# A change to a kernel

A Trainium2 kernel in raw Bass. Each change is traced through the code before it is run; then its result is given, and at the end why.

## The inputs

From the reference program:

~~~python
D_MODEL = 1024
BATCH = 1
SEQ = 2048
DEPTH = 1
HEAD_DIM = 64
ATTN_WIDTH = D_MODEL // 2
N_HEADS = ATTN_WIDTH // HEAD_DIM
N_KV_HEADS = 2
KV_GROUP = N_HEADS // N_KV_HEADS
KV_WIDTH = N_KV_HEADS * HEAD_DIM
WINDOW = 128
ATTN_BLOCK = 128
ROPE_THETA = 10000.0
NEG_INF = -1e30
LRU_WIDTH = D_MODEL - ATTN_WIDTH
LRU_BLOCKS = 8
LRU_BLOCK_DIM = LRU_WIDTH // LRU_BLOCKS
CONV_WIDTH = 4
LRU_C = 8.0
MIX_WIDTH = ATTN_WIDTH + LRU_WIDTH
IN_WIDTH = ATTN_WIDTH + 2 * KV_WIDTH + 2 * LRU_WIDTH
N_EXPERTS = 64
TOP_K = 8
N_GROUPS = 8
TOPK_GROUPS = 4
D_EXPERT = D_MODEL // 4
ROUTED_SCALE = 2.5
MOE_BLOCK = 128
ALPHA = (2.0 * DEPTH) ** 0.25
BETA = (8.0 * DEPTH) ** -0.25
NORM_EPS = 1e-5
kernel_name = "hymba_swa_rglru_moe_deepnorm"
_drawn_inputs = setup_inputs
def setup_inputs(seed: int = 0) -> dict:
    key = jax.random.key(seed)
    ks = jax.random.split(key, 32)
    L = DEPTH
    f32 = jnp.float32
    def nrm(k, shape, scale):
        return jax.random.normal(k, shape, f32) * scale
    u = jax.random.uniform(ks[8], (L, LRU_WIDTH), f32, minval=0.9, maxval=0.999)
    s = u ** (1.0 / LRU_C)
    lam = jnp.log(s) - jnp.log1p(-s)
    return {
        "x": nrm(ks[0], (BATCH, SEQ, D_MODEL), 1.0),
        "w_in": nrm(ks[1], (L, D_MODEL, IN_WIDTH), D_MODEL ** -0.5),
        "conv_w": nrm(ks[2], (L, CONV_WIDTH, LRU_WIDTH), CONV_WIDTH ** -0.5),
        "conv_b": nrm(ks[3], (L, LRU_WIDTH), 0.02),
        "w_rg": nrm(ks[4], (L, LRU_BLOCKS, LRU_BLOCK_DIM, LRU_BLOCK_DIM), LRU_BLOCK_DIM ** -0.5),
        "b_rg": nrm(ks[5], (L, LRU_WIDTH), 0.02),
        "w_ig": nrm(ks[6], (L, LRU_BLOCKS, LRU_BLOCK_DIM, LRU_BLOCK_DIM), LRU_BLOCK_DIM ** -0.5),
        "b_ig": nrm(ks[7], (L, LRU_WIDTH), 0.02),
        "lam": lam,
        "sinks": nrm(ks[9], (L, N_HEADS), 0.5),
        "g_attn": 1.0 + nrm(ks[10], (L, ATTN_WIDTH), 0.02),
        "g_lru": 1.0 + nrm(ks[11], (L, LRU_WIDTH), 0.02),
        "w_out": nrm(ks[12], (L, MIX_WIDTH, D_MODEL), MIX_WIDTH ** -0.5 * BETA),
        "ln1_g": 1.0 + nrm(ks[13], (L, D_MODEL), 0.02),
        "ln1_b": nrm(ks[14], (L, D_MODEL), 0.02),
        "w_router": nrm(ks[15], (L, D_MODEL, N_EXPERTS), D_MODEL ** -0.5),
        "e_bias": nrm(ks[16], (L, N_EXPERTS), 0.01),
        "w_gate": nrm(ks[17], (L, N_EXPERTS, D_MODEL, D_EXPERT), D_MODEL ** -0.5),
        "w_up": nrm(ks[18], (L, N_EXPERTS, D_MODEL, D_EXPERT), D_MODEL ** -0.5),
        "w_down": nrm(ks[19], (L, N_EXPERTS, D_EXPERT, D_MODEL), D_EXPERT ** -0.5 * BETA),
        "ws_gate": nrm(ks[20], (L, D_MODEL, D_EXPERT), D_MODEL ** -0.5),
        "ws_up": nrm(ks[21], (L, D_MODEL, D_EXPERT), D_MODEL ** -0.5),
        "ws_down": nrm(ks[22], (L, D_EXPERT, D_MODEL), D_EXPERT ** -0.5 * BETA),
        "ln2_g": 1.0 + nrm(ks[23], (L, D_MODEL), 0.02),
        "ln2_b": nrm(ks[24], (L, D_MODEL), 0.02),
    }
def setup_inputs(seed=0):
    import zlib
    import numpy as np
    out = dict(_drawn_inputs(seed))
    spreads = {}
    factors = {'b_rg': 4.924, 'b_ig': 4.215, 'sinks': 4.88, 'ln2_g': 2.912, 'ln2_b': 2.849}
    for name, (base, spread) in spreads.items():
        noise = np.random.default_rng([zlib.crc32(name.encode()), seed]).standard_normal(out[name].shape)
        drawn = base * np.exp(spread * noise) if base else spread * noise
        out[name] = __import__('jax').numpy.asarray(drawn.astype(out[name].dtype))
    for name, factor in factors.items():
        out[name] = (out[name] * factor).astype(out[name].dtype)
    return out
~~~

## The kernel

This version passes the check below. Parts that the changes do not touch are left out, as marked.

~~~python
from contextlib import ExitStack
import numpy as np
import concourse.bass as bass
from concourse import mybir
P = 128
D = 1024
SEQ = 2048
TILES = SEQ // P
KC = D // P
HD = 64
HEADS = 8
KVH = 2
ATT = 512
LRU = 512
LC = LRU // P
# ... lines 16 to 18 left out
GROUP = 4
GT = GROUP * P
# ... lines 21 to 24 left out
EG_SIZE = EXPERTS // EGROUPS
# ... lines 26 to 48 left out
    def __init__(self, sem, per_turn, lead=0):
        self.sem, self.per_turn, self.lead = sem, per_turn, lead
    def wait(self, eng, turn, count):
        eng.wait_ge(self.sem, turn * self.per_turn + (count + self.lead))
def carry_wait(eng, passed):
    eng.sem_inc(passed, 1)
class Bank:
    def __init__(self, ctx, nc, name, shape, uses, sem, lead=0):
        self.tile = ctx.enter_context(nc.psum_tensor(name, shape, F))
        self.full = Marks(sem(name + "_full").sem, uses, lead)
        self.done = Marks(sem(name + "_done").sem, uses, lead)
    def wait_free(self, eng, turn, use):
        self.done.wait(eng, turn, use)
    def wait_full(self, eng, turn, use):
        self.full.wait(eng, turn, use + 1)
    def wait_done(self, eng, turn, use):
        self.done.wait(eng, turn, use + 1)
def numbered(names, banks):
    return {n: (banks[i % len(banks)], i // len(banks)) for i, n in enumerate(names)}
def bcast(ap, axis, n):
    pairs = [list(x) for x in ap.ap]
    pairs.insert(axis, [0, n])
    return bass.AP(tensor=ap.tensor, offset=ap.offset, ap=pairs)
def mixer(nc, passed, x, w_in, conv_w, conv_b, w_rg, b_rg, w_ig, b_ig, lam, sinks, g_attn, g_lru,
          ident_h, cos_h, sin_h, mask_h, maskf_h, mixed, ssa, ssl):
    spent = []
    with ExitStack() as ctx:
        def sb(name, shape, dt=F):
            return ctx.enter_context(nc.sbuf_tensor(name, shape, dt))
        def sem(name, per_turn=1):
            spent.append(nc.alloc_semaphore(name=name))
            return Marks(spent[-1], per_turn)
        win = sb("win", [P, KC, IN_W])
        xs = [sb(f"xs{i}", [P, D]) for i in range(GROUP)]
        xT = sb("xT", [P, KC, GT])
# ... lines 84 to 88 left out
        A2 = sb("A2", [P, LC, GT])
        wr = sb("wr", [P, LC, P])
        wi = sb("wi", [P, LC, P])
        ident = sb("ident", [P, P])
        cos = sb("cos", [P, TILES, HD // 2])
        sin = sb("sin", [P, TILES, HD // 2])
        nsin = sb("nsin", [P, TILES, HD // 2])
        low = sb("low", [P, P], I32)
        keep = sb("keep", [P, 2, P])
        cw = sb("cw", [P, TAPS, LC])
        vecs = sb("vecs", [P, 6, LC])
        cb, brg, big, lamc, gat, glr = (vecs[:, i, :] for i in range(6))
        sp = sb("sp", [P, 8, LC])
        nsink = sb("nsink", [P, HEADS])
        first = sb("first", [P, GROUPS])
        tiny = sb("tiny", [P, 1])
        ones = sb("ones", [P, 1])
        carry = sb("carry", [P, LC])
        R0 = sb("R0", [P, 10, HD])
        R1 = sb("R1", [P, 10, HD])
        QK = sb("QK", [P, 5, 2, HD])
        qT = sb("qT", [P, 4, P])
        kT = sb("kT", [P, GROUP + 1, P])
        V = sb("V", [P, GROUP + 1, P])
        S = sb("S", [P, HEADS, P])
        Pr = sb("Pr", [P, HEADS, P])
        PTc = sb("PTc", [P, HEADS, P])
# ... lines 116 to 123 stand in the diff
        for c in range(LC):
            p_uses += [f"rg{c}", f"ig{c}"]
# ... lines 126 to 139 stand in the diff
        T = numbered(t_uses, psT)
        U = numbered(p_uses, psP)
        consts_in = sem("consts_in", 0)
# ... lines 143 to 150 left out
        conv = sem("conv", 4 * LC)
        halo = sem("halo")
        ix_s = sem("ix_s")
        lexp = sem("lexp", 3 * LC)
# ... lines 155 to 157 left out
        scan_s = sem("scan_s", LC)
        carry_s = sem("carry_s")
        lr_s = sem("lr_s", LC)
        lrsq_s = sem("lrsq_s", LC)
# ... lines 162 to 167 left out
        mx_s = sem("mx_s", GROUP)
        nm_s = sem("nm_s", GROUP)
        ds_s = sem("ds_s", GROUP)
# ... lines 171 to 179 stand in the diff
            w_v = w_in[0].rearrange("(k p) n -> p k n", p=P)
            sp_.dma_start(ident[:], ident_h).then_inc(ident_lam_in.sem, 16)
            for t in range(GROUP):
                sp_.dma_start(xs[t][:], x[0, t * P:(t + 1) * P, :]).then_inc(x_in[t].sem, 16)
            sp_.dma_start(win[:, :, XR_COL:YG_COL], w_v[:, :, XR_COL:YG_COL]).then_inc(wxr_in.sem, 16)
            with nc.allow_non_contiguous_dma("small constants"):
                sp_.dma_start(cos[:], cos_h.rearrange("(n p) d -> p n d", p=P)).then_inc(consts_in.sem, 16)
                sp_.dma_start(sin[:], sin_h.rearrange("(n p) d -> p n d", p=P)).then_inc(consts_in.sem, 16)
# ... lines 188 to 195 stand in the diff
                    wv = w_[0].rearrange("(c h) i j -> h i c j", h=2)
                    for h in range(2):
                        sp_.dma_start(t_[h * HD:(h + 1) * HD, :, h * HD:(h + 1) * HD], wv[h]).then_inc(consts_in.sem, 16)
            sp_.wait_ge(consts_in.sem, 16 * N_CONST + 32)
            sp_.dma_start(win[:, :, :XR_COL], w_v[:, :, :XR_COL]).then_inc(wqkv_in.sem, 16)
            sp_.dma_start(win[:, :, YG_COL:], w_v[:, :, YG_COL:]).then_inc(wyg_in.sem, 16)
            for t in range(GROUP):
                sp_.wait_ge(psT[t % 2].full.sem, t // 2 + 1)
                sp_.dma_start(xs[t][:], x[0, GT + t * P:GT + (t + 1) * P, :]).then_inc(x_in[t].sem, 16)
            def load_x(t, g):
                b, u = T[f"x{t}"]
                b.wait_full(sp_, g, u)
                carry_wait(sp_, passed)
                with sp_.If(g < GROUPS - 1):
                    row = nc.s_assert_within(((g + 2) & (GROUPS - 1)) * GT + t * P, 0, SEQ - P,
                                             skip_runtime_bounds_check_because="the group's number is masked")
                    sp_.dma_start(xs[t][:], x[0, bass.ds(row, P), :]).then_inc(x_in[t].sem, 16)
# ... lines 213 to 220 stand in the diff
            with sp_.Fori(0, GROUPS) as g:
                for t in range(GROUP - 1):
                    store_attention(t, g)
                load_x(0, g)
                load_x(1, g)
                lrT_s.wait(sp_, g, 1)
                carry_wait(sp_, passed)
                for t in range(GROUP):
                    sp_.dma_start(mixed[bass.ds(g * GROUP + t, 1), :, 4:8, :].rearrange("a p k t -> p (a k) t"),
# ... lines 230 to 233 left out
            lru_out.wait(sp_, GROUPS, 0)
            att_out[0].wait(sp_, GROUPS, 0)
            att_out[1].wait(sp_, GROUPS, 0)
        @block.gpsimd
        def _(pool):
# ... lines 239 to 242 left out
            nc.gpsimd.memset(V[:, 0, :], 0.0).then_inc(ring.sem, 1)
            nc.gpsimd.memset(carry[:], 0.0).then_inc(carry_s.sem, 1)
            nc.gpsimd.memset(XR[:, :, 0:TAPS - 1], 0.0).then_inc(halo.sem, 1)
            nc.gpsimd.memset(tiny[:], 1e-30).then_inc(zeroed.sem, 1)
# ... lines 247 to 257 stand in the diff
                    carry_wait(pool, passed)
                    nc.gpsimd.tensor_tensor(A2[:, 0, :], A2[:, 0, :], A2[:, c, :], ALU.add).then_inc(lrsum_s.sem, 1)
                b, u = U[f"pv{GROUP-1}"]
# ... lines 261 to 266 stand in the diff
                act.dma_start(lamc, lam[0].rearrange("(c p) -> p c", p=P)).then_inc(ident_lam_in.sem, 16)
            act.wait_ge(ident_lam_in.sem, 32)
            nc.scalar.activation(sp[:, 0, :], lamc, ACT.Abs).then_inc(setup_act.sem, 1)
# ... lines 270 to 275 left out
            def evac_x(t, g):
                b, u = T[f"x{t}"]
                b.wait_full(act, g, u)
                nc.scalar.activation(xT[:, :, t * P:(t + 1) * P], b.tile[:], ACT.Copy).then_inc(b.done.sem, 1)
            def evac_qk(t, g):
                b, u = T[f"qk{t}"]
# ... lines 282 to 285 left out
                nc.scalar.activation(kT[:, t + 1, :], b.tile[:, 4, :], ACT.Copy).then_inc(b.done.sem, 1)
            def gelu(c, g):
                b, u = U[f"yg{c}"]
                b.wait_full(act, g, u)
                nc.scalar.activation(XC[:, c, :], b.tile[:], ACT.Gelu_apprx_tanh).then_inc(b.done.sem, 1)
            def prev_scores(t, g, halves=range(2)):
                for r in halves:
                    psS.full.wait(act, g, 2 * t + r + 1)
                    carry_wait(act, passed)
                    bias = first[:, bass.ds(g, 1)] if t == 0 else 0.0
                    nc.scalar.activation(heads_of[r], psS.tile[:, :, :, 0:P],
                                         ACT.Identity, bias=bias).then_inc(prev_s.sem, 1)
            def exps(t, g):
                ds_s.wait(act, g, t + 1)
                b, u = T[f"p{t-1}"] if t else T[f"p{GROUP-1}"]
                if t:
                    b.wait_full(act, g, u)
                nc.scalar.activation(es, ds, ACT.Exp)
                for h in range(HEADS):
                    e = nc.scalar.activation(Pr[:, h, :], S[:, h, :], ACT.Exp, scale=HD ** -0.5,
                                             bias=nm[:, h:h + 1], accum_out=den[:, h:h + 1])
# ... lines 307 to 316 stand in the diff
            for t in range(GROUP):
                act.wait_ge(psT[t % 2].full.sem, t // 2 + 1)
                nc.scalar.activation(xT[:, :, t * P:(t + 1) * P], psT[t % 2].tile[:], ACT.Copy).then_inc(psT[t % 2].done.sem, 1)
            with act.Fori(0, GROUPS) as g:
                halo.wait(act, g, 1)
                for c in range(LC):
                    b, u = U[f"xr{c}"]
                    b.wait_full(act, g, u)
                    nc.scalar.activation(XR[:, c, TAPS - 1:], b.tile[:], ACT.Copy).then_inc(b.done.sem, 1)
                act.wait_ge(consts_in.sem, 16 * N_CONST + 32)
                lr_s.wait(act, g, 0)
                for c in range(LC):
                    for name, dst, bias in (("rg", RG, brg), ("ig", IG, big)):
                        b, u = U[f"{name}{c}"]
                        b.wait_full(act, g, u)
                        nc.scalar.activation(dst[:, c, :], b.tile[:], ACT.Sigmoid,
                                             bias=bias[:, c:c + 1]).then_inc(b.done.sem, 1)
# ... lines 334 to 339 left out
                b, u = U["ssq"]
                act.wait_ge(setup_dve.sem, 4)
                for c in range(LC):
                    b, u = U[f"rg{c}"]
                    b.wait_done(act, g, u)
                    nc.scalar.activation(A[:, c, :], RG[:, c, :], ACT.Exp, scale=sp[:, 5, c:c + 1]).then_inc(lexp.sem, 1)
                    nc.scalar.activation(A2[:, c, :], RG[:, c, :], ACT.Exp, scale=sp[:, 6, c:c + 1]).then_inc(lexp.sem, 1)
                    nc.scalar.activation(RG[:, c, :], RG[:, c, :], ACT.Tanh, scale=sp[:, 7, c:c + 1]).then_inc(lexp.sem, 1)
                exps(0, g)
                for t in range(1, GROUP):
# ... lines 350 to 353 left out
                    if t == 1:
                        q1_s.wait(act, g, 1)
                        nc.scalar.activation(A2[:], A2[:], ACT.Sqrt, bias=tiny[:]).then_inc(sqrt_s.sem, 1)
                    exps(t, g)
                    square_o(t - 1, g)
                for c in range(LC - 1):
                    lr_square(c, g)
# ... lines 361 to 369 stand in the diff
            nc.vector.tensor_scalar(nsin[:], sin[:], -1.0, None, ALU.mult).then_inc(setup_dve.sem, 1)
            dve.wait_ge(setup_act.sem, 4)
            nc.vector.tensor_tensor(sp[:, 4, :], sp[:, 2, :], sp[:, 3, :], ALU.add).then_inc(setup_dve.sem, 1)
# ... lines 373 to 378 left out
            def rope_part(part, t, g):
                name, lo, nh = (("q", 0, HEADS), ("kv", HEADS, KVH))[part]
                b, u = U[f"{name}{t}"]
                n = g * GROUP + t
                v = b.tile[:, 0:nh * HD].rearrange("p (h s d) -> p h s d", h=nh, s=2)
                c1 = cos[:, bass.ds(n, 1), :]
                s1 = sin[:, bass.ds(n, 1), :]
                s2 = nsin[:, bass.ds(n, 1), :]
# ... lines 387 to 389 left out
                for s in range(2):
                    nc.vector.tensor_tensor(r0[:, :, s, :], v[:, :, s, :], c1.to_broadcast([P, nh, HD // 2]), ALU.mult)
                nc.vector.tensor_tensor(r1[:, :, 0, :], v[:, :, 1, :], s2.to_broadcast([P, nh, HD // 2]), ALU.mult)
                last = nc.vector.tensor_tensor(r1[:, :, 1, :], v[:, :, 0, :], s1.to_broadcast([P, nh, HD // 2]), ALU.mult)
                if part:
                    if t == GROUP - 1:
                        ring.wait(dve, g, 2)
                    last = nc.vector.tensor_copy(V[:, t + 1, :], b.tile[:, P:2 * P])
                last.then_inc(b.done.sem, 1)
# ... lines 399 to 413 left out
            def current(t, g, r):
                prev_s.wait(dve, g, 2 * t + r + 1)
                carry_wait(dve, passed)
                nc.vector.copy_predicated(heads_of[r], bcast(bcast(low[:], 1, 2), 1, KVH),
                                          psS.tile[:, :, :, P:2 * P]).then_inc(psS.done.sem, 1)
            def scores_max(t, g):
                psS.done.wait(dve, g, 2 * t + 2)
                nc.vector.tensor_reduce(mx, S[:], AX.X, ALU.max).then_inc(mx_s.sem, 1)
                mx_s.wait(dve, g, t + 1)
                exp_s.wait(dve, g, t)
                nc.vector.scalar_tensor_tensor(out=nm, in0=mx, scalar=-HD ** -0.5, in1=nsink[:],
                                               op0=ALU.mult, op1=ALU.min).then_inc(nm_s.sem, 1)
                nm_s.wait(dve, g, t + 1)
                nc.vector.tensor_tensor(ds, nm, nsink[:], ALU.subtract).then_inc(ds_s.sem, 1)
            def denominators(t, g):
                exp_s.wait(dve, g, t + 1)
# ... lines 430 to 435 stand in the diff
                nc.vector.tensor_tensor(PTc[:], b.tile[:], bcast(keep[:, 0, :], 1, HEADS), ALU.mult)
                nc.vector.tensor_tensor(PTp[:], b.tile[:], bcast(keep[:, 1, :], 1, HEADS), ALU.mult).then_inc(b.done.sem, 1)
# ... lines 438 to 456 stand in the diff
                for c in range(LC):
                    b, u = U[f"xr{c}"]
                    b.wait_done(dve, g, u)
                    nc.vector.tensor_scalar(XC[:, c, :], XR[:, c, 0:GT], cw[:, 0, c:c + 1], cb[:, c:c + 1],
# ... lines 461 to 465 left out
                conv.wait(dve, g, 4 * LC)
                nc.vector.tensor_copy(XR[:, :, 0:TAPS - 1], XR[:, :, GT:GT + TAPS - 1]).then_inc(halo.sem, 1)
                rope(0, g)
                for c in range(LC):
                    b, u = U[f"ig{c}"]
# ... lines 471 to 476 left out
                lexp.wait(dve, g, 3 * LC)
                nc.vector.scalar_tensor_tensor(out=A2[:], in0=A2[:], scalar=1.0, in1=RG[:],
                                               op0=ALU.add, op1=ALU.mult).then_inc(q1_s.sem, 1)
# ... lines 480 to 492 stand in the diff
                    evac_o(t - 1, g)
                    if t == 1:
                        sqrt_s.wait(dve, g, 1)
                        ix_s.wait(dve, g, 1)
                        nc.vector.tensor_tensor(IG[:], IG[:], A2[:], ALU.mult).then_inc(b_s.sem, 1)
                    if t == 2:
                        b_s.wait(dve, g, 1)
                        carry_s.wait(dve, g, 1)
                        for c in range(LC):
                            nc.vector.tensor_tensor_scan(out=RG[:, c, :], data0=A[:, c, :], data1=IG[:, c, :],
                                                         initial=carry[:, c:c + 1], op0=ALU.mult, op1=ALU.add).then_inc(scan_s.sem, 1)
                scan_s.wait(dve, g, LC)
                nc.vector.tensor_copy(carry[:], RG[:, :, GT - 1]).then_inc(carry_s.sem, 1)
                def gate(c):
# ... lines 507 to 516 stand in the diff
                lrsq_s.wait(dve, g, LC)
# ... lines 518 to 525 stand in the diff
            def project_T(name, col, g, ks=range(KC)):
                b, u = U[name]
                if ks[0] == 0:
# ... lines 529 to 531 left out
                if ks[-1] == KC - 1:
                    m.then_inc(b.full.sem, 1)
            def qkv(part, t, g, ks=range(KC)):
                name, col, n = (("q", Q_COL, ATT), ("kv", KV_COL, 2 * P))[part]
                b, u = U[f"{name}{t}"]
# ... lines 537 to 541 left out
                if ks[-1] == KC - 1:
                    m.then_inc(b.full.sem, 1)
            def turn_qk(t, g):
                b, u = T[f"qk{t}"]
                rope_s.wait(pe, g, t + 1)
                b.wait_free(pe, g, u)
                for c in range(5):
                    m = nc.tensor.transpose(b.tile[:, c, :], QK[:, c, :, :].rearrange("p j d -> p (j d)"), ident[:])
                m.then_inc(b.full.sem, 1)
            def scores(t, g, halves):
                b, u = T[f"qk{t}"]
# ... lines 553 to 555 left out
                for r in halves:
                    psS.wait_free(pe, g, 2 * t + r)
                    for i in range(2):
                        for j in range(KVH):
                            m = nc.tensor.matmul(psS.tile[:, j, i, :], qT[j * HD:(j + 1) * HD, 2 * r + i, :],
                                                 kT[j * HD:(j + 1) * HD, t:t + 2, :].rearrange("p a b -> p (a b)"),
                                                 start=True, stop=True)
# ... lines 563 to 569 stand in the diff
                m.then_inc(b.full.sem, 1)
            def pv(t, g):
                bt, ut = T[f"p{t}"]
                bt.wait_done(pe, g, ut)
                b, u = U[f"pv{t}"]
# ... lines 575 to 593 stand in the diff
                    m = nc.tensor.transpose(b.tile[:, k, :], xs[t][:, k * P:(k + 1) * P], ident[:])
                m.then_inc(b.full.sem, 1)
            def next_x(t, g):
                b, u = T[f"x{t}"]
# ... lines 598 to 600 left out
            for t in range(GROUP):
                pe.wait_ge(x_in[t].sem, 16)
                if t >= 2:
                    pe.wait_ge(psT[t % 2].done.sem, t // 2)
                turn_x(t, psT[t % 2])
            for b in psT:
                pe.wait_ge(b.done.sem, GROUP // 2)
            with pe.Fori(0, GROUPS) as g:
                psT[0].done.wait(pe, g, 0)
                psT[1].done.wait(pe, g, -1)
                pe.wait_ge(wxr_in.sem, 16)
                for c in range(LC):
                    project_T(f"xr{c}", XR_COL + c * P, g)
                pe.wait_ge(wqkv_in.sem, 16)
                qkv(0, 0, g)
                qkv(1, 0, g)
                pe.wait_ge(consts_in.sem, 16 * N_CONST + 32)
                for c in range(LC):
                    conv.wait(pe, g, 4 * (c + 1))
                    for name, w in (("rg", wr), ("ig", wi)):
                        b, u = U[f"{name}{c}"]
                        b.wait_free(pe, g, u)
                        nc.tensor.matmul(b.tile[:], w[:, c, :], XC[:, c, :], start=True, stop=True).then_inc(b.full.sem, 1)
# ... lines 624 to 632 left out
                for t in range(1, GROUP):
                    for n, ks in enumerate((early, late)):
                        if t < GROUP - 1:
                            qkv(0, t + 1, g, ks)
                        else:
# ... lines 638 to 645 stand in the diff
                    if t < GROUP - 1:
# ... lines 647 to 653 stand in the diff
                for t in range(1, GROUP):
                    next_x(t, g)
                b, u = U["ssq"]
                lrsum_s.wait(pe, g, 2)
                lrsq_s.wait(pe, g, LC)
# ... lines 659 to 668 stand in the diff
        self.n, self.turn, self.slot = turn * 2 + k, turn + k // 2, k % 2
    def next(self):
        return Step(self.turn, 1) if self.slot == 0 else Step(self.turn, 2)
    def wait(self, eng, sem, behind=0, per=1, of=None):
        eng.wait_ge(sem, (self.n + 1 - behind) * per + ((of - per) if of else 0))
# ... lines 674 to 680 left out
def two_deep(eng, steps, head, tail):
# ... lines 682 to 694 left out
    last = steps // 2 - 1
# ... lines 696 to 708 left out
def output_and_route(nc, passed, x, w_out, ln1_g, ln1_b, w_router, e_bias, ident_h, before_h, mixed, ssa, ssl,
                     htab, hT_d, mask, cum, raw_gu, prefetch, row_out, hT_out, spent):
    with ExitStack() as ctx:
        def sb(name, shape, dt=F):
            return ctx.enter_context(nc.sbuf_tensor(name, shape, dt))
        def ps(name, shape):
            return ctx.enter_context(nc.psum_tensor(name, shape, F))
        def sem(name):
            return ctx.enter_context(nc.semaphore(name))
        wo = raw_gu[:].rearrange("p s k n -> p (s k n)").rearrange("p (k n) -> p k n", n=D)
# ... lines 719 to 721 left out
        ident = sb("ident2", [P, P])
        before = sb("before", [P, EGROUPS, EGROUPS])
# ... lines 724 to 760 left out
        psT = ps("psT_2", [P, KC, P])
        psR = ps("psR", [P, 512])
        consts_in = sem("consts2_in")
        wo_in = [sem(f"wo_in{i}") for i in range(KC // 2)]
# ... lines 765 to 787 left out
        wt_s = sem("wt_s")
        TOPK_STEPS = 15
        block = ctx.enter_context(nc.Block())
# ... lines 791 to 798 stand in the diff
                load_wo(h)
            sp.dma_start(xt[0][:], x[0, 0:P, :]).then_inc(xt_in[0], 16)
            sp.dma_start(mT[1][:], mixed[1]).then_inc(mixed_in[1], 16)
            sp.dma_start(xt[1][:], x[0, P:2 * P, :]).then_inc(xt_in[1], 16)
            def stores(s):
                s.wait(sp, w_s)
                carry_wait(sp, passed)
                sp.dma_start(htab[bass.ds(s.n * P, P), :], row[s.slot][:]).then_inc(row_out[s.slot], 16)
                s.wait(sp, hT_s)
                carry_wait(sp, passed)
                sp.dma_start(hT_d[bass.ds(s.n, 1)].rearrange("a p k t -> p (a k) t"),
                             hT[s.slot][:]).then_inc(hT_out[s.slot], 16)
            def loads(s):
                s.wait(sp, mlo_s)
                carry_wait(sp, passed)
                sp.dma_start(mT[s.slot][:], mixed[bass.ds(s.n + 2, 1)].rearrange("a p k t -> p (a k) t")).then_inc(mixed_in[s.slot], 16)
                s.wait(sp, xa_s)
                carry_wait(sp, passed)
                sp.dma_start(xt[s.slot][:], x[0, bass.ds((s.n + 2) * P, P), :]).then_inc(xt_in[s.slot], 16)
# ... lines 818 to 821 left out
        def _(pool):
# ... lines 823 to 827 left out
            def rsqrt(s):
                s.wait(pool, stat_s, per=3)
                carry_wait(pool, passed)
# ... lines 831 to 833 left out
            def low(s):
                s.wait(pool, mhi_s)
                carry_wait(pool, passed)
# ... lines 837 to 839 left out
        def _(act):
            with nc.allow_non_contiguous_dma("small constants"):
                act.dma_start(wr[:], w_router[0].rearrange("(k p) n -> p k n", p=P)).then_inc(consts_in, 16)
                act.dma_start(ident[:], ident_h).then_inc(consts_in, 16)
                act.dma_start(before[:], bcast(before_h, 0, P)).then_inc(consts_in, 16)
                act.dma_start(gain[:], bcast(ln1_g[0], 0, P)).then_inc(consts_in, 16)
                act.dma_start(bias[:], bcast(ln1_b[0], 0, P)).then_inc(consts_in, 16)
                act.dma_start(ebias[:], bcast(e_bias[0], 0, P)).then_inc(consts_in, 16)
            act.wait_ge(consts_set, 3)
            nc.scalar.activation(rms[:, 0, :], ssa, ACT.Sqrt, scale=1.0 / ATT, bias=eps[:]).then_inc(consts_set, 1)
            nc.scalar.activation(rms[:, 1, :], ssl, ACT.Sqrt, scale=1.0 / LRU, bias=eps[:]).then_inc(consts_set, 1)
            def high(s):
                s.wait_slot(act, mixed_in, per=16)
                if not isinstance(s.n, int) or s.n >= 2:
# ... lines 854 to 860 stand in the diff
            def head(s):
                if not (isinstance(s.n, int) and s.n == TILES - 1):
                    high(s.next())
# ... lines 864 to 869 left out
            def turned(s):
                s.wait(act, hTps_s)
                act.wait_ge(hT_out[s.slot], 16 * s.turn)
                nc.scalar.activation(hT[s.slot][:], psT[:], ACT.Copy).then_inc(hT_s, 1)
# ... lines 874 to 879 left out
        def _(dve):
# ... lines 881 to 883 left out
            for c in range(KC):
                dve.wait_ge(wohi_s, c + 1)
                nc.vector.tensor_tensor(wo_lo[:, c, :], wo[:, c, :], wo_hi[:, c, :], ALU.subtract).then_inc(wolo_s, 1)
            dve.wait_ge(consts_in, 16 * 6)
            def head(s):
# ... lines 889 to 903 left out
                carry_wait(dve, passed)
# ... lines 905 to 916 left out
            def chain(s, done):
                def link(ins):
# ... lines 919 to 921 left out
                    dve.wait_ge(topk_s, s.n * TOPK_STEPS + done)
                    return done
                return link
            def group_best(s):
# ... lines 926 to 928 left out
                carry_wait(dve, passed)
                for e in range(EGROUPS):
                    last = nc.vector.max(g8[:, e, :], sel[:, e * EG_SIZE:(e + 1) * EG_SIZE])
# ... lines 932 to 941 left out
            def choose(s):
# ... lines 943 to 952 left out
                carry_wait(dve, passed)
                link(nc.vector.max(top[:], msel[:]))
                carry_wait(dve, passed)
# ... lines 956 to 958 left out
                nc.vector.tensor_tensor(cum[:, bass.ds(s.n + 1, 1), :].rearrange("p a e -> p (a e)"),
                                        cum[:, bass.ds(s.n, 1), :].rearrange("p a e -> p (a e)"), m, ALU.add).then_inc(wt_s, 1)
# ... lines 961 to 970 left out
        def _(pe):
# ... lines 972 to 990 left out
            def turn(s):
                pe.wait_ge(consts_in, 16 * 6)
# ... lines 993 to 1004 left out
def place_rows(nc, ident_h, tri_h, token_h, blockno_h, mask, cum, dpf, dbf, tv, table, n_turns,
               shared_in, raw_gu, raw_d, s_gu, s_d, prefetch, row_out, hT_out):
    with ExitStack() as ctx:
        def sb(name, shape, dt=F):
            return ctx.enter_context(nc.sbuf_tensor(name, shape, dt))
# ... lines 1010 to 1014 left out
        ident = sb("ident3", [P, P])
# ... lines 1016 to 1038 left out
        consts_in = ctx.enter_context(nc.semaphore("consts3_in"))
# ... lines 1040 to 1056 left out
        def _(sp):
            sp.dma_start(trif[:], tri_h).then_inc(consts_in, 16)
            sp.dma_start(ident[:], ident_h).then_inc(consts_in, 16)
            sp.dma_start(token[:], token_h).then_inc(consts_in, 16)
            sp.dma_start(blockno[:], blockno_h).then_inc(consts_in, 16)
# ... lines 1062 to 1066 left out
        def _(pe):
# ... lines 1068 to 1075 left out
            for j in range(2):
                nc.tensor.matmul(psRow[0:1, j * P:(j + 1) * P], code[:, j:j + 1], ident[:], start=True, stop=True).then_inc(row_s, 1)
# ... lines 1078 to 1084 left out
        def _(dve):
            done = [0]
            def link(ins):
                done[0] += 1
                ins.then_inc(seq, 1)
                dve.wait_ge(seq, done[0])
            nc.vector.tensor_copy(maskb[:], mask[:]).then_inc(cast_s, 1)
            dve.wait_ge(consts_in, 64)
# ... lines 1093 to 1129 left out
            for n in range(TILES):
                last = nc.vector.max(d8[:, n, :], dm[:, n, :])
# ... lines 1132 to 1144 left out
def shared_and_dispatch(nc, passed, s_gu, s_d, ident_h, iota_h, pad_h, htab, hT_d, acc, dpf, dbf, tv, idx, prefetch):
    with ExitStack() as ctx:
        def sb(name, shape, dt=F):
            return ctx.enter_context(nc.sbuf_tensor(name, shape, dt))
        def ps(name, shape):
            return ctx.enter_context(nc.psum_tensor(name, shape, F))
        def sem(name):
            return ctx.enter_context(nc.semaphore(name))
        ident = sb("ident4", [P, P])
# ... lines 1154 to 1166 left out
        OB = [sb(f"OB{i}", [P, TOP_K, BLOCKS], FR) for i in range(2)]
# ... lines 1168 to 1174 left out
        consts_in = sem("consts4_in")
# ... lines 1176 to 1193 left out
        def _(sp):
            def load_hT(n, k):
                sp.dma_start(hT[k][:], hT_d[bass.ds(n, 1)].rearrange("a p k t -> p (a k) t")).then_inc(hT_in[k], 16)
            def load_h(n, k):
                sp.dma_start(h[k][:], htab[bass.ds(n * P, P), 0:D]).then_inc(h_in[k], 16)
# ... lines 1199 to 1205 left out
            def load(s):
                s.wait(sp, hTlo_s)
                carry_wait(sp, passed)
                load_hT(s.n + 2, s.slot)
            def store(s):
                s.wait(sp, out_s)
                carry_wait(sp, passed)
                sp.dma_start(acc[bass.ds(s.n * P, P), :], out[s.slot][:]).then_inc(acc_out[s.slot], 16)
# ... lines 1214 to 1225 left out
        def _(act):
            act.dma_start(ident[:], ident_h).then_inc(consts_in, 16)
            act.dma_start(iota[:], bcast(iota_h, 0, P)).then_inc(consts_in, 16)
            act.dma_start(pad[:], pad_h).then_inc(consts_in, 16)
# ... lines 1230 to 1246 left out
        def _(dve):
# ... lines 1248 to 1251 left out
            dve.wait_ge(consts_in, 48)
# ... lines 1253 to 1264 left out
            def one_hot(s):
                s.wait_two_behind(dve, disp_s)
                for k in range(TOP_K):
                    nc.vector.tensor_scalar(OP[s.slot][:, k, :], iota[:, 0:P], dpf[:, bass.ds(s.n, 1), k], None, ALU.is_equal)
                    last = nc.vector.tensor_scalar(OB[s.slot][:, k, :], iota[:], dbf[:, bass.ds(s.n, 1), k],
                                                   tv[:, bass.ds(s.n, 1), k], ALU.is_equal, ALU.mult)
                last.then_inc(hot_s, 1)
# ... lines 1272 to 1283 left out
        def _(pe):
            def head(s):
# ... lines 1286 to 1294 left out
                if isinstance(s.n, int) and s.n == 0:
                    pe.wait_ge(consts_in, 48)
# ... lines 1297 to 1322 left out
    for w, sm, dst in zip((w_gate, w_up, w_down), loaded, (wgu[:, slot, :, 0:FE], wgu[:, slot, :, FE:], wd[:, slot])):
        eng.dma_start(dst, w[0, expert].rearrange("(k p) n -> p k n", p=P)).then_inc(sm, 16)
def experts(nc, passed, w_gate, w_up, w_down, ident_h, htab, acc, table, n_turns, idx, wgu, wd, loaded):
    with ExitStack() as ctx:
        def sb(name, shape, dt=F):
            return ctx.enter_context(nc.sbuf_tensor(name, shape, dt))
        def ps(name, shape):
            return ctx.enter_context(nc.psum_tensor(name, shape, F))
        def sem(name):
            return ctx.enter_context(nc.semaphore(name))
# ... lines 1333 to 1337 left out
        ident = sb("ident5", [P, P])
# ... lines 1339 to 1474 left out
        def _(act):
            act.dma_start(ident[:], ident_h).then_inc(ident_in, 16)
            def evac_x(nth, slot):
                for h in range(2):
                    act.wait_ge(turned[h], nth)
                    nc.scalar.activation(xT_hi[slot][:, h * HALF:(h + 1) * HALF, :], psX[h][:], ACT.Copy).then_inc(xhi_s[h], 1)
# ... lines 1481 to 1531 left out
        def _(dve):
            def evac_x(h, nth, slot):
                dve.wait_ge(xhi_s[h], nth)
                at = slice(h * HALF, (h + 1) * HALF)
                nc.vector.tensor_tensor(xT_lo[slot][:, at, :], psX[h][:], xT_hi[slot][:, at, :], ALU.subtract).then_inc(xlo_s[h], 1)
# ... lines 1537 to 1680 left out
def final_norm(nc, passed, ln2_g, ln2_b, acc, out):
    PAIRS = TILES // 2
    with ExitStack() as ctx:
        def sb(name, shape, dt=F):
            return ctx.enter_context(nc.sbuf_tensor(name, shape, dt))
        def sem(name):
            return ctx.enter_context(nc.semaphore(name))
# ... lines 1688 to 1692 left out
        junk = sb("junk6", [P, D])
# ... lines 1694 to 1731 left out
        def _(pool):
            nc.gpsimd.memset(nhalf[:], -0.5).then_inc(nhalf_s, 1)
            pool.wait_ge(nhalf_s, 1)
            done = [0]
# ... lines 1736 to 1768 left out
        def _(act):
# ... lines 1770 to 1777 left out
            def squares(g):
                act.wait_ge(nmean_s, g + 1)
                act.wait_ge(total_s, g + 1)
                nc.scalar.activation(junk[:], z[:, 2 * g + 1, :], ACT.Square, bias=nmean[:, g:g + 1],
                                     accum_out=square[:, g:g + 1]).then_inc(square_s, 1)
# ... lines 1783 to 1824 left out
def decoder_layer(nc, x, w_in, conv_w, conv_b, w_rg, b_rg, w_ig, b_ig, lam, sinks, g_attn, g_lru, w_out,
# ... lines 1826 to 1831 left out
    with ExitStack() as ctx:
        def sb(name, shape, dt=F):
            return ctx.enter_context(nc.sbuf_tensor(name, shape, dt))
        ssa = sb("ssa", [P, TILES])
        ssl = sb("ssl", [P, TILES])
# ... lines 1837 to 1839 left out
        passed = ctx.enter_context(nc.semaphore("passed"))
# ... lines 1841 to 1856 left out
        with ExitStack() as routing:
            def sbr(name, shape):
                return routing.enter_context(nc.sbuf_tensor(name, shape, F))
# ... lines 1860 to 1916 left out
~~~

## The check

Each version is built for the chip and then run in the instruction-level simulator with its race detector on. The run must end, and the outputs must be finite and agree with the reference within bounds. A version can fail by a data race, a semaphore race, a deadlock, NaN or inf, wrong values, a read of memory that it has not written, or a refusal by the build. The simulator fills memory that was never written with NaN and refuses most reads of bytes that still belong to an earlier tile.

## Change 1, to the kernel above

~~~diff
--- before.py
+++ after.py
@@ -116,8 +116,9 @@
         PTp = sb("PTp", [P, HEADS, P])
         small = sb("small", [P, 8, HEADS])
         mx, nm, ds, es, den, dtot, rden = (small[:, i, :] for i in range(7))
-        O = sb("O", [P, ATT])
-        junk = sb("junk", [P, ATT])
+        OSQ = sb("OSQ", [P, 4, P])
+        OS2 = sb("OS2", [P, 2, P])
+        osum = sb("osum", [P, GROUP, P])
         MT = [sb(f"MT{i}", [P, 4, P]) for i in range(2)]
         t_uses = ["qk0"]
         p_uses = [f"xr{c}" for c in range(LC)] + ["q0", "kv0"]
@@ -126,14 +127,14 @@
         p_uses += ["yg0", "yg1", "q1", "kv1"]
         for t in range(1, GROUP):
             if t < GROUP - 1:
-                t_uses += [f"qk{t}"] + ([f"o{t-2}"] if t >= 2 else []) + [f"p{t-1}"]
+                t_uses += [f"qk{t}", f"p{t-1}"]
                 p_uses += [f"q{t+1}", f"kv{t+1}", f"pv{t-1}"]
         last = GROUP - 1
-        t_uses += [f"qk{last}", f"o{last-2}", f"p{last-1}", f"o{last-1}", f"p{last}"]
-        t_uses += ["x0", "x1", "x2", "x3", f"o{last}"]
+        t_uses += [f"qk{last}", f"p{last-1}", f"p{last}"]
+        t_uses += ["x0", "x1", "x2", "x3"]
         p_uses += ["yg2", f"pv{last-1}", "yg3", f"pv{last}", "ssq"]
-        assert len(t_uses) == 16
-        psT = [Bank(ctx, nc, f"psT{i}", [P, 8, P], 8, sem, GROUP // 2) for i in range(2)]
+        assert len(t_uses) == 12
+        psT = [Bank(ctx, nc, f"psT{i}", [P, 8, P], 6, sem, GROUP // 2) for i in range(2)]
         psP = [Bank(ctx, nc, f"psP{i}", [P, 512], (len(p_uses) + 1 - i) // 2, sem) for i in range(2)]
         psS = Bank(ctx, nc, "psS", [P, KVH, 2, 2 * P], 2 * GROUP, sem)
         heads_of = [S[:].rearrange("p (j c) n -> p j c n", j=KVH)[:, :, 2 * r:2 * r + 2, :] for r in range(2)]
@@ -171,9 +172,12 @@
         exp_s = sem("exp_s", GROUP)
         den_s = sem("den_s", GROUP)
         rd_s = sem("rd_s", GROUP)
-        osq_s = sem("osq_s", GROUP)
+        pn_s = sem("pn_s", GROUP)
+        mt_s = sem("mt_s", GROUP)
+        os2_s = sem("os2_s", GROUP)
+        osum_s = sem("osum_s", GROUP)
         att_out = [sem(f"att_out{i}", 32) for i in range(2)]
-        N_CONST = 13
+        N_CONST = 14
         block = ctx.enter_context(nc.Block())
         @block.sync
         def _(sp_):
@@ -188,8 +192,11 @@
                 sp_.dma_start(low[:], mask_h).then_inc(consts_in.sem, 16)
                 sp_.dma_start(keep[:], maskf_h).then_inc(consts_in.sem, 16)
                 sp_.dma_start(cw[:], conv_w[0].rearrange("k (c p) -> p k c", p=P)).then_inc(consts_in.sem, 16)
-                for dst, v in ((cb, conv_b), (brg, b_rg), (big, b_ig), (gat, g_attn), (glr, g_lru)):
+                for dst, v in ((cb, conv_b), (brg, b_rg), (big, b_ig), (glr, g_lru)):
                     sp_.dma_start(dst, v[0].rearrange("(c p) -> p c", p=P)).then_inc(consts_in.sem, 16)
+                for j in range(KVH):
+                    sp_.dma_start(gat[j * HD:(j + 1) * HD, :],
+                                  g_attn[0].rearrange("(j c d) -> j d c", j=KVH, d=HD)[j]).then_inc(consts_in.sem, 16)
                 sp_.dma_start(nsink[:], bcast(sinks[0], 0, P)).then_inc(consts_in.sem, 16)
                 sp_.wait_ge(zeroed.sem, 2)
                 for w_, t_ in ((w_rg, wr), (w_ig, wi)):
@@ -213,8 +220,7 @@
                 with sp_.Else():
                     sp_.nop()
             def store_attention(t, g):
-                b, u = T[f"o{t}"]
-                b.wait_done(sp_, g, u)
+                mt_s.wait(sp_, g, t + 1)
                 carry_wait(sp_, passed)
                 sp_.dma_start(mixed[bass.ds(g * GROUP + t, 1), :, 0:4, :].rearrange("a p k t -> p (a k) t"),
                               MT[t % 2][:]).then_inc(att_out[t % 2].sem, 16)
@@ -247,11 +253,26 @@
             nc.gpsimd.memset(ones[:], 1.0).then_inc(zeroed.sem, 1)
             nc.gpsimd.memset(first[:, 1:], 0.0).then_inc(zeroed.sem, 1)
             nc.gpsimd.memset(first[:, 0:1], NEG).then_inc(zeroed.sem, 1)
+            def add_squares(t, g):
+                b, u = U[f"pv{t}"]
+                b.wait_done(pool, g, u)
+                osum_s.wait(pool, g, t)
+                carry_wait(pool, passed)
+                nc.gpsimd.tensor_tensor(OS2[:], OSQ[:, 0:2, :], OSQ[:, 2:4, :], ALU.add).then_inc(os2_s.sem, 1)
+                os2_s.wait(pool, g, t + 1)
+                if t == 0:
+                    b, u = U["ssq"]
+                    b.wait_free(pool, g, 0)
+                carry_wait(pool, passed)
+                nc.gpsimd.tensor_tensor(osum[:, t, :], OS2[:, 0, :], OS2[:, 1, :], ALU.add).then_inc(osum_s.sem, 1)
             with pool.Fori(0, GROUPS) as g:
+                for t in range(GROUP - 2):
+                    add_squares(t, g)
                 psS.full.wait(pool, g, 2 * GROUP)
                 ring.wait(pool, g, 2)
                 carry_wait(pool, passed)
                 nc.gpsimd.tensor_copy(kT[:, 0, :], kT[:, GROUP, :]).then_inc(ring.sem, 1)
+                add_squares(GROUP - 2, g)
                 for c in (1, 2):
                     lrsq_s.wait(pool, g, c + 1)
                     lrsum_s.wait(pool, g, c - 1)
@@ -261,6 +282,7 @@
                 b.wait_full(pool, g, u)
                 carry_wait(pool, passed)
                 nc.gpsimd.tensor_copy(V[:, 0, :], V[:, GROUP, :]).then_inc(ring.sem, 1)
+                add_squares(GROUP - 1, g)
         @block.scalar
         def _(act):
             with nc.allow_non_contiguous_dma("small constants"):
@@ -307,10 +329,9 @@
                 e.then_inc(exp_s.sem, 1)
             def square_o(t, g):
                 b, u = U[f"pv{t}"]
-                b.wait_done(act, g, u)
-                carry_wait(act, passed)
-                nc.scalar.activation(junk[:], O[:], ACT.Square,
-                                     accum_out=ssa[:, bass.ds(g * GROUP + t, 1)]).then_inc(osq_s.sem, 1)
+                mt_s.wait(act, g, t + 1)
+                os2_s.wait(act, g, t)
+                nc.scalar.activation(OSQ[:].rearrange("p c n -> p (c n)"), b.tile[:], ACT.Square).then_inc(b.done.sem, 1)
             def lr_square(c, g):
                 lr_s.wait(act, g, c + 1)
                 nc.scalar.activation(A2[:, c, :], XC[:, c, :], ACT.Square).then_inc(lrsq_s.sem, 1)
@@ -361,9 +382,10 @@
                 gelu(3, g)
                 evac_x(0, g)
                 lr_square(LC - 1, g)
-                for t in range(1, GROUP):
+                evac_x(1, g)
+                square_o(GROUP - 1, g)
+                for t in range(2, GROUP):
                     evac_x(t, g)
-                square_o(GROUP - 1, g)
         @block.vector
         def _(dve):
             dve.wait_ge(consts_in.sem, 16 * N_CONST + 32)
@@ -430,6 +452,8 @@
                 nc.vector.tensor_tensor(dtot, den, es, ALU.add).then_inc(den_s.sem, 1)
                 den_s.wait(dve, g, t + 1)
                 nc.vector.reciprocal(rden, dtot).then_inc(rd_s.sem, 1)
+                rd_s.wait(dve, g, t + 1)
+                nc.vector.tensor_tensor(Pr[:], Pr[:], bcast(rden, 2, P), ALU.mult).then_inc(pn_s.sem, 1)
             def evac_p(t, g):
                 b, u = T[f"p{t}"]
                 b.wait_full(dve, g, u)
@@ -438,19 +462,12 @@
             def evac_o(t, g):
                 b, u = U[f"pv{t}"]
                 b.wait_full(dve, g, u)
-                rd_s.wait(dve, g, t + 1)
-                osq_s.wait(dve, g, t)
-                nc.vector.tensor_tensor(O[:].rearrange("p (h d) -> p h d", h=HEADS),
-                                        b.tile[:].rearrange("p (h d) -> p h d", h=HEADS),
-                                        bcast(rden, 2, HD), ALU.mult).then_inc(b.done.sem, 1)
-            def evac_ot(t, g):
-                b, u = T[f"o{t}"]
-                b.wait_full(dve, g, u)
                 if t >= 2:
                     att_out[t % 2].wait(dve, g, 16)
                 else:
                     att_out[t % 2].wait(dve, g, 0)
-                nc.vector.tensor_tensor(MT[t % 2][:], b.tile[:, 0:4, :], bcast(gat, 2, P), ALU.mult).then_inc(b.done.sem, 1)
+                nc.vector.tensor_tensor(MT[t % 2][:], b.tile[:].rearrange("p (c n) -> p c n", c=4), bcast(gat, 2, P),
+                                        ALU.mult).then_inc(mt_s.sem, 1)
             with dve.Fori(0, GROUPS) as g:
                 halo.wait(dve, g, 1)
                 lru_out.wait(dve, g, 0)
@@ -480,13 +497,11 @@
                 for t in range(1, GROUP):
                     if t < GROUP - 1:
                         rope_part(0, t + 1, g)
+                    denominators(t - 1, g)
                     current(t, g, 0)
-                    denominators(t - 1, g)
                     evac_p(t - 1, g)
                     current(t, g, 1)
                     scores_max(t, g)
-                    if t >= 2:
-                        evac_ot(t - 2, g)
                     if t < GROUP - 1:
                         rope_part(1, t + 1, g)
                         rope_sum(t + 1, g)
@@ -507,10 +522,9 @@
                     b, u = U[f"yg{c}"]
                     b.wait_done(dve, g, u)
                     nc.vector.tensor_tensor(XC[:, c, :], XC[:, c, :], RG[:, c, :], ALU.mult).then_inc(lr_s.sem, 1)
+                denominators(GROUP - 1, g)
                 for c in range(LC - 1):
                     gate(c)
-                denominators(GROUP - 1, g)
-                evac_ot(GROUP - 2, g)
                 gate(LC - 1)
                 evac_p(GROUP - 1, g)
                 evac_o(GROUP - 1, g)
@@ -518,8 +532,8 @@
                 nc.vector.tensor_tensor(XC[:], XC[:], bcast(glr, 2, GT), ALU.mult).then_inc(lrT_s.sem, 1)
                 b, u = U["ssq"]
                 b.wait_full(dve, g, u)
-                nc.vector.tensor_copy(ssl[:, bass.ds(g * GROUP, GROUP)], b.tile[:, 0:GROUP]).then_inc(b.done.sem, 1)
-                evac_ot(GROUP - 1, g)
+                nc.vector.tensor_copy(ssl[:, bass.ds(g * GROUP, GROUP)], b.tile[:, 0:GROUP])
+                nc.vector.tensor_copy(ssa[:, bass.ds(g * GROUP, GROUP)], b.tile[:, GROUP:2 * GROUP]).then_inc(b.done.sem, 1)
         @block.tensor
         def _(pe):
             pe.wait_ge(ident_lam_in.sem, 32)
@@ -563,7 +577,7 @@
                     m.then_inc(psS.full.sem, 1)
             def turn_p(t, g):
                 b, u = T[f"p{t}"]
-                exp_s.wait(pe, g, t + 1)
+                pn_s.wait(pe, g, t + 1)
                 b.wait_free(pe, g, u)
                 for h in range(HEADS):
                     m = nc.tensor.transpose(b.tile[:, h, :], Pr[:, h, :], ident[:])
@@ -575,19 +589,11 @@
                 b.wait_free(pe, g, u)
                 if t == 0:
                     ring.wait(pe, g, 2)
-                for h in range(HEADS):
-                    kv = (h // 4) * HD
-                    nc.tensor.matmul(b.tile[:, h * HD:(h + 1) * HD], PTp[:, h, :], V[:, t, kv:kv + HD], start=True, stop=False)
-                    m = nc.tensor.matmul(b.tile[:, h * HD:(h + 1) * HD], PTc[:, h, :], V[:, t + 1, kv:kv + HD],
-                                         start=False, stop=True)
-                m.then_inc(b.full.sem, 1)
-            def turn_o(t, g):
-                bp, up = U[f"pv{t}"]
-                bp.wait_done(pe, g, up)
-                b, u = T[f"o{t}"]
-                b.wait_free(pe, g, u)
-                for c in range(4):
-                    m = nc.tensor.transpose(b.tile[:, c, :], O[:, c * P:(c + 1) * P], ident[:])
+                for keys, left, first_part in ((PTp, V[:, t, :], True), (PTc, V[:, t + 1, :], False)):
+                    for j in range(KVH):
+                        m = nc.tensor.matmul(b.tile[j * HD:(j + 1) * HD, :], left[:, j * HD:(j + 1) * HD],
+                                             keys[:, 4 * j:4 * j + 4, :].rearrange("p c n -> p (c n)"),
+                                             start=first_part, stop=not first_part)
                 m.then_inc(b.full.sem, 1)
             def turn_x(t, b):
                 for k in range(KC):
@@ -638,8 +644,6 @@
                             project_T("yg2", YG_COL + 2 * P, g, ks)
                         if n == 0:
                             turn_qk(t, g)
-                            if t >= 2:
-                                turn_o(t - 2, g)
                     scores(t, g, (0,))
                     turn_p(t - 1, g)
                     scores(t, g, (1,))
@@ -647,7 +651,6 @@
                         qkv(1, t + 1, g)
                     pv(t - 1, g)
                 project_T("yg3", YG_COL + 3 * P, g)
-                turn_o(GROUP - 2, g)
                 turn_p(GROUP - 1, g)
                 next_x(0, g)
                 pv(GROUP - 1, g)
@@ -659,10 +662,12 @@
                 b.wait_free(pe, g, u)
                 for t in range(GROUP):
                     for c in (0, LC - 1):
-                        m = nc.tensor.matmul(b.tile[:, t:t + 1], A2[:, c, t * P:(t + 1) * P], ones[:, 0:1],
-                                             start=(c == 0), stop=(c == LC - 1))
+                        nc.tensor.matmul(b.tile[:, t:t + 1], A2[:, c, t * P:(t + 1) * P], ones[:, 0:1],
+                                         start=(c == 0), stop=(c == LC - 1))
+                osum_s.wait(pe, g, GROUP)
+                for t in range(GROUP):
+                    m = nc.tensor.matmul(b.tile[:, GROUP + t:GROUP + t + 1], osum[:, t, :], ones[:, 0:1], start=True, stop=True)
                 m.then_inc(b.full.sem, 1)
-                turn_o(GROUP - 1, g)
     return spent
 class Step:
     def __init__(self, turn, k):
@@ -791,8 +796,13 @@
         @block.sync
         def _(sp):
             def load_wo(h):
-                sp.dma_start(wo[:, 2 * h:2 * h + 2, :],
-                             w_out[0, 2 * h * P:(2 * h + 2) * P, :].rearrange("(k p) n -> p k n", p=P)).then_inc(wo_in[h], 16)
+                if h >= 2:
+                    sp.dma_start(wo[:, 2 * h:2 * h + 2, :],
+                                 w_out[0, 2 * h * P:(2 * h + 2) * P, :].rearrange("(k p) n -> p k n", p=P)).then_inc(wo_in[h], 16)
+                    return
+                for j in range(KVH):
+                    rows = w_out[0, j * ATT // KVH:(j + 1) * ATT // KVH, :].rearrange("(c d) n -> d c n", d=HD)
+                    sp.dma_start(wo[j * HD:(j + 1) * HD, 2 * h:2 * h + 2, :], rows[:, 2 * h:2 * h + 2, :]).then_inc(wo_in[h], 16)
             load_wo(0)
             sp.dma_start(mT[0][:], mixed[0]).then_inc(mixed_in[0], 16)
             for h in range(1, KC // 2):
@@ -854,7 +864,7 @@
                     act.wait_ge(proj_s, (s.n - 1) * 2)
                 nc.scalar.activation(mT_hi[s.slot][:], mT[s.slot][:], ACT.Copy).then_inc(mhi_s, 1)
             for c in range(KC):
-                act.wait_ge(wo_in[c // 2], 16)
+                act.wait_ge(wo_in[c // 2], 32 if c < 4 else 16)
                 nc.scalar.activation(wo_hi[:, c, :], wo[:, c, :], ACT.Copy).then_inc(wohi_s, 1)
                 if c == 0:
                     high(Step(0, 0))
~~~

### Trace

1. The hunks in order.
- Buffers: `O` and `junk` go; `OSQ`, `OS2`, `osum` come.
- Bank uses: `t_uses` loses all `o*`, 16 to 12; `psT` goes from 8 to 6 uses per turn.
- Semaphores: `osq_s` goes; `pn_s`, `mt_s`, `os2_s`, `osum_s` come; `N_CONST` becomes 14.
- `gat` is loaded in two halves; `store_attention` waits on `mt_s`.
- Pool gains `add_squares` (OSQ, OS2, osum).
- ACT: `square_o` reads PSUM `pv` into OSQ and increments `done`; the tail order of `evac_x` changes.
- DVE: `Pr` is normalised in place, `evac_o` writes MT, `evac_ot` goes, `ssa` is copied from `ssq`.
- PE: `turn_p` waits on `pn_s`, `pv` gives a transposed output, `turn_o` goes, `ssq` gains four columns.
- Next phase: `load_wo` permutes rows; waits become 32 for c < 4.

2. Space. O + junk = 4 KiB per partition; OSQ 2 + OS2 1 + osum 2 = 5 KiB. Growth is 1 KiB; the total cannot be formed exactly because declarations are left out.

3. Constants. Five vector loads become four plus two for `gat`, so 13 + 1 = 14. The expression `"(j c d) -> j d c"` taken at `[j]` gives gat[64j+d, c] = g_attn[256j+64c+d]. Is that the layout of `pv`? Output partition 64j+d, column (c, n) comes from head 4j+c, which is feature 64(4j+c)+d. It agrees. `load_wo` takes rows 256j + 64c + d into wo[64j+d, c], also the same; two DMAs give 32 for c = 0..3. Closed.

4. `pv` flags. PTp matmuls have start=True for j=0 (partitions 0-63) and j=1 (64-127); PTc matmuls follow with start=False. Does the second start clear the first's bits? The Trainium skill's PSUM page limits the clearing to the quadrants written, and the halves use different quadrants. Output is 512 fp32 columns, one bank. Closed.

5. `ssq`. The group at column t is closed before osum's single-matmul groups start at column 4+t. A later clear affects bits, not data. The sum over c (Pool) and over partitions (ones) covers all 512 features of normalised O before the gain. Right values.

6. `Pr`. ACT writes it in `exps(t)`, `exp_s` releases DVE, DVE rescales, `pn_s` releases `turn_p(t)`. `exps(t+1)` first does `b.wait_full(act, g, u)` for p{t}, so it overwrites `Pr`, `den` and `es` after both readers. For t=0 of the next trip, ACT has already waited for x0, which PE issues after `turn_p(3)`; matmuls complete in program order. Closed.

7. Pool chain. `square_o(t)` waits `os2_s` ≥ 4g+t, so OSQ is free. `add_squares` waits for pv{t} done (the ACT increment), then `osum_s` ≥ 4g+t before rewriting OS2. At t=0 `b.wait_free(pool, g, 0)` on the `ssq` bank: `p_uses` has 29 entries, `ssq` is index 28 on psP[0] with 15 uses; the value is 15g, which the previous trip's `ssq` done reaches. PE has finished with osum. Operands are all SBUF, legal for Pool.

8. Deadlock? In trip t, PE runs scores half 0, then `turn_p(t-1)` waiting `pn_s` = 4g+t. DVE runs `denominators(t-1)` before `current(t, g, 0)` and needs only `exps(t-1)`. `evac_p` waits p full, `current(t, g, 1)` waits ACT's second half, which needs scores half 1 behind `done` from half 0. kv3 (index 22, psP[0]) needs pv0 done from `square_o(0)`, which needs `evac_o(0)`. At the tail: gate(3) → evac_p(3) → pv(3) → evac_o(3) → square_o(3) → add_squares(3) → ssq. x1 needs p3 done and comes after pv(3), so ACT's `evac_x(1)` before `square_o(3)` does not block it. No cycle in the printed lines.

9. MT. `evac_o(t)` waits `att_out[t%2]` at 32g or 32g+16, and the store waits `mt_s` = 4g+t+1. Closed. DVE and ACT both read the pv bank, but `mt_s` orders them.

10. psT numbering. Indices: qk0 0, qk1 1, p0 2, qk2 3, p1 4, qk3 5, p2 6, p3 7, x0 8, x1 9, x2 10, x3 11. psT[0]: qk0, p0, p1, p2, x0, x2. psT[1]: qk1, qk2, qk3, p3, x1, x3. Uses 0..5 each, lead 2.

11. The PE loop head, which the diff leaves alone: `psT[0].done.wait(pe, g, 0)` and `psT[1].done.wait(pe, g, -1)`. What did -1 leave out before? In the old list x0..x3 were indices 11..14 and o3 was 15, so psT[1]'s last use was o3, evacuated to MT. Leaving it pending was harmless, since x0 and x2 were the earlier psT[1] uses.

12. Now with g=1: the psT[0] wait is 6+2 = 8, meaning x2 of trip 0 is evacuated. The psT[1] wait is 6+(-1+2) = 7. The done count is 2 from the prologue, then 3, 4, 5 for qk1..qk3, 6 for p3, 7 for x1, 8 for x3. The wait passes at x1. The copy `xT[:, :, 3*P:4*P]` by `evac_x(3, g)` is not covered. In later trips it is the same: 6g+1 against the needed 6g+2.

13. Does anything else order `evac_x(3)` before `project_T("xr0")`? ACT's tail is evac_x(0), lr_square(3), evac_x(1), square_o(3), evac_x(2), evac_x(3). The latest ACT event reaching PE through psT[0] is evac_x(2). PE's `ssq` waits: `lrsq_s` comes from lr_square(3); `osum_s` goes back to square_o(3); both precede evac_x(3). xr0's bank (psP[0]) was last used by `ssq`, whose done comes from DVE after PE's own matmuls. xr1's bank (psP[1]) was last used by pv3, done by square_o(3). `wxr_in` was satisfied long before. Only xr2, waiting for xr0's evacuation on ACT behind evac_x(3), is safely ordered.

14. Does xr0 read those columns? The matmul line of `project_T` is left out, but its [P, 512] output is evacuated by `XR[:, c, TAPS - 1:]` over all GT = 512 tokens, and `xT` is the turned input, refilled each trip by `evac_x`. All four token tiles enter, so columns 384-511 of `xT` are read by PE while ACT may be writing them.

15. Weighing. Layout, sums, new semaphores and the Pool chain hold. The fault is the stale `-1`: x3 now occupies the slot that it allowed to remain open. The read and write of `xT` tile 3 have no ordering from the second trip on. If the read came early, values would also be wrong, but the detector should report the conflict first. The forecast is a data race on `xT` between ACT's `evac_x(3)` and PE's xr0/xr1 projections.

Verdict before the run: it fails with a data race (chance of passing: 5 in 100).

### Result

The version failed with a data race.

~~~text
RaceCondition: Single-core race (core 0)
READ(xT) without proper synchronization with prior op WRITE(xT) which is Activation instruction #102, but this READ is only synchronized with Activation instructions through #101.
Prior Instruction I-610 : ACT Activation wait:S[psT1_full]>=R[Activation_tmp_605] out=[dt.float32@xT_set+384:[[4096, 128], [512, 8], [1, 128]]] in=[dt.float32@psT1_set:[[1024, 128], [1, 1024]], 0, 1, 0] func=ActivationFunctionType.Copy  update:S[psT1_done]++1
Current Instruction I-1105 :  PE Matmult wait:S[psP0_done]>=R[PE_tmp_1102] out=[dt.float32@psP0_set:[[512, 128], [1, 512]]] in=[dt.float32@xT_set:[[4096, 128], [1, 512]], dt.float32@win_set+768:[[14336, 128], [1, 128]]] start_tensor_calc=True stop_tensor_calc=False tile_size=(128, 128) tile_position=(0, 0) 
~~~

## Trying a fix

Steps 11 to 13 found this fault. Instruction #102, I-610, is `evac_x(3, g)`: it writes `xT` from offset 384 and updates `psT1_done`. I-1105 is an xr projection reading `xT`, synchronized only through #101. The stale `-1` in `psT[1].done.wait(pe, g, -1)` must become 0.

~~~diff
--- before.py
+++ after.py
@@ -614,5 +614,5 @@
             with pe.Fori(0, GROUPS) as g:
                 psT[0].done.wait(pe, g, 0)
-                psT[1].done.wait(pe, g, -1)
+                psT[1].done.wait(pe, g, 0)
                 pe.wait_ge(wxr_in.sem, 16)
                 for c in range(LC):
~~~

The wait becomes 6g+2 on `psT1_done`, which is x3's evacuation in the previous trip; in trip 0 the prologue's two increments meet it. ACT reaches `evac_x(3, g)` after x3's transposes, which PE issues before the loop end, so no cycle appears. The risk is a second fault behind the first, in the new Pool chain, the `ssq` columns, the MT stores or a left-out line. Chance of passing: 80 in 100.

The patched version passed the check.

The pass confirms that the race on `xT` is gone and that no second fault appeared; it tests no single new count alone, and the patched version was not run on a chip. The patch cures the fault: 6g+2 includes x3's evacuation, which xr0 must follow. All of change 1's rework stays. The printed lines show no other stale offset to mend.

## Why change 1 failed

Of a bank's own uses, a wait for its count covers just those whose increments fit within that count; an offset written by hand excuses by position, whichever use stands there.

In the passing kernel x3 was index 14, on `psT[0]`, whose wait for 8g+2 covered it. The last use of `psT[1]` was o3, and the -1 excused only that.

The deciding rule comes from the code's counts and the message. A chip would be exposed too: the Trainium skill's architecture overview says engines run in parallel and order only through semaphores, so PE could read stale or half-written columns (not run).

The trace in hindsight. The forecast before the first run was right, by the real cause. Steps 11 to 13 decided it: the stale -1, then 6g+1 against 6g+2, then no other path ordering `evac_x(3)` before xr0.

Step 13 is false in "Only xr2 ... is safely ordered": xr3 follows xr2 on PE and waits for xr1's evacuation on ACT, so xr2 and xr3 are both ordered; xr0 and xr1 are exposed.

Step 14 rested on the left-out matmul of `project_T`; the message's read of 512 `xT` columns settles it. The patched version's pass agrees in the simulator with the closings of steps 3 to 9.

To carry over. When uses are added to, removed from or moved within a list dealt round-robin onto banks, renumber every bank and recheck each wait with a hand-written offset: an offset that excused one bank's last use may now excuse a use that the next trip depends on.
